# A change to a kernel

A Trainium2 kernel in raw Bass. Each change is traced through the code before it is run; then its result is given, and at the end why.

## The inputs

From the reference program:

~~~python
D_MODEL = 1024
BATCH = 1
SEQ = 1024
DEPTH = 1
DEC_BATCH = 1
DEC_SEQ = 32
PAST_LEN = 256
CHUNK = 64
HEAD_DIM = 64
N_HEADS_FOX = D_MODEL // (2 * HEAD_DIM)
N_HEADS_SWA = D_MODEL // (2 * HEAD_DIM)
N_KV_SWA = 2
GQA_GROUP = N_HEADS_SWA // N_KV_SWA
WINDOW = 128
WIN_CHUNKS = WINDOW // CHUNK
BAND = (WIN_CHUNKS + 1) * CHUNK
Q_BLOCK = 128
NUM_BUCKETS = 32
MAX_DISTANCE = 128
D_FOX = N_HEADS_FOX * HEAD_DIM
D_SWA_Q = N_HEADS_SWA * HEAD_DIM
D_SWA_KV = N_KV_SWA * HEAD_DIM
D_MIX = D_FOX + D_SWA_Q
N_IN = 3 * D_FOX + N_HEADS_FOX + D_SWA_Q + 2 * D_SWA_KV
SPLIT_POINTS = (D_FOX, 2 * D_FOX, 3 * D_FOX, 3 * D_FOX + N_HEADS_FOX,
                3 * D_FOX + N_HEADS_FOX + D_SWA_Q,
                3 * D_FOX + N_HEADS_FOX + D_SWA_Q + D_SWA_KV)
D_FF = -(-8 * D_MODEL // (3 * 256)) * 256
ATTN_SCALE = HEAD_DIM ** -0.5
RMS_EPS = 1e-6
FORGET_BIAS_MEAN = 2.0
NEG_INF = -1e30
kernel_name = "hymba_fox_swa_streaming_step"
_drawn_inputs = setup_inputs
def setup_inputs(seed: int = 0) -> dict:
    key = jax.random.key(seed)
    ks = jax.random.split(key, 20)
    nrm = lambda k, shape, scale: jax.random.normal(k, shape, jnp.float32) * scale
    swa_len = min(WINDOW, PAST_LEN)
    return {
        "x_prompt": nrm(ks[0], (BATCH, SEQ, D_MODEL), 1.0),
        "x_sample": nrm(ks[1], (DEC_BATCH, DEC_SEQ, D_MODEL), 1.0),
        "cache_fox_k": nrm(ks[2], (DEPTH, DEC_BATCH, PAST_LEN, N_HEADS_FOX, HEAD_DIM), 1.0),
        "cache_fox_v": nrm(ks[3], (DEPTH, DEC_BATCH, PAST_LEN, N_HEADS_FOX, HEAD_DIM), 1.0),
        "cache_fox_logf": jax.nn.log_sigmoid(FORGET_BIAS_MEAN + nrm(ks[4], (DEPTH, DEC_BATCH, PAST_LEN, N_HEADS_FOX), 1.0)),
        "cache_swa_k": nrm(ks[5], (DEPTH, DEC_BATCH, swa_len, N_KV_SWA, HEAD_DIM), 1.0),
        "cache_swa_v": nrm(ks[6], (DEPTH, DEC_BATCH, swa_len, N_KV_SWA, HEAD_DIM), 1.0),
        "rel_bias": nrm(ks[7], (NUM_BUCKETS, N_HEADS_SWA), 0.5),
        "g_attn": 1.0 + nrm(ks[8], (DEPTH, D_MODEL), 0.02),
        "w_in": nrm(ks[9], (DEPTH, D_MODEL, N_IN), D_MODEL ** -0.5),
        "b_forget": FORGET_BIAS_MEAN + nrm(ks[10], (DEPTH, N_HEADS_FOX), 0.1),
        "sinks": nrm(ks[11], (DEPTH, N_HEADS_SWA), 0.5),
        "g_out_a": 1.0 + nrm(ks[12], (DEPTH, D_FOX), 0.02),
        "g_out_b": 1.0 + nrm(ks[13], (DEPTH, D_SWA_Q), 0.02),
        "w_out": nrm(ks[14], (DEPTH, D_MIX, D_MODEL), D_MIX ** -0.5),
        "g_ffn": 1.0 + nrm(ks[15], (DEPTH, D_MODEL), 0.02),
        "w_gate": nrm(ks[16], (DEPTH, D_MODEL, D_FF), D_MODEL ** -0.5),
        "w_up": nrm(ks[17], (DEPTH, D_MODEL, D_FF), D_MODEL ** -0.5),
        "w_down": nrm(ks[18], (DEPTH, D_FF, D_MODEL), D_FF ** -0.5),
        "g_final": 1.0 + nrm(ks[19], (D_MODEL,), 0.02),
    }
def setup_inputs(seed=0):
    import zlib
    import numpy as np
    out = dict(_drawn_inputs(seed))
    spreads = {}
    factors = {'sinks': 8.0, 'g_out_a': 5.353, 'g_out_b': 5.293, 'g_ffn': 5.109, 'g_final': 2.833}
    for name, (base, spread) in spreads.items():
        noise = np.random.default_rng([zlib.crc32(name.encode()), seed]).standard_normal(out[name].shape)
        drawn = base * np.exp(spread * noise) if base else spread * noise
        out[name] = __import__('jax').numpy.asarray(drawn.astype(out[name].dtype))
    for name, factor in factors.items():
        out[name] = (out[name] * factor).astype(out[name].dtype)
    return out
~~~

## The kernel

This version passes the check below. Parts that the changes do not touch are left out, as marked.

~~~python
import numpy as np
from contextlib import ExitStack
import concourse.bass as bass
from concourse import mybir
F32 = mybir.dt.float32
F32R = mybir.dt.float32r
BF16 = mybir.dt.bfloat16
ALU = mybir.AluOpType
ACT = mybir.ActivationFunctionType
P = 128
D = 1024
KB = D // P
SEQ = 1024
DEC = 32
TOK = SEQ + DEC
TILES = 9
# ... lines 17 to 34 left out
def rows_of(t):
    return P if t < TILES - 1 else DEC
# ... lines 37 to 43 left out
WU = [(half, t) for half in range(2) for t in range(TILES)]
NWU = len(WU)
# ... lines 46 to 51 left out
WB0 = [sum(len(w_blocks(t)) for _, t in WU[:u]) for u in range(NWU + 1)]
FCH = ((0, 512), (512, 512), (SEQ, DEC))
def make_fox():
    units = []
    for c in range(2):
        for b in range(4 * c + 4):
            q0 = max(512 * c, b * P)
            units.append((c, b, b * P, P, q0, 512 * c + 512 - q0, b >= 4 * c, b == 0, b == 4 * c + 3))
    units.append((2, 9, TOK, P, SEQ, DEC, False, True, False))
    units.append((2, 10, TOK + P, P, SEQ, DEC, False, False, False))
    units.append((2, 8, SEQ, DEC, SEQ, DEC, True, False, True))
    return units
FU = make_fox()
NFU = len(FU)
NX = PAIRS * NFU
SEGS = [(t, 0, (t + 1) * P, t * P, True) for t in range(4)]
for _t in range(4, 8):
    SEGS += [(_t, 0, 512, None, False), (_t, 512, (_t + 1) * P - 512, _t * P - 512, True)]
SEGS.append((8, SEQ, DEC + PAST, 0, True))
NSEG = len(SEGS)
LEAD = 9
def seg_at(v):
    k = v + LEAD
    return (k // NFU, k % NFU) if 0 <= k < PAIRS * NFU and k % NFU < NSEG else None
# ... lines 76 to 79 left out
def lo_done(x):
    return sum(has_lo(y // 3) for y in range(x + 1))
FILL_W = {s: n for s, n in enumerate((5, 5, 5, 5, 6, 6, 6, 5, 5, 5, 5, 5, 5, 5, 5, 6, 6, 6, 6, 6))}
FILL_X = {v: 5 for v in range(-LEAD, 0)}
FILL_X.update(enumerate((3, 2, 3, 2, 3, 3, 3, 3, 3, 2, 3, 2, 3, 2, 2)))
for _i in range(1, PAIRS - 1):
    FILL_X.update((NFU * _i + _j, _n) for _j, _n in enumerate((5, 5, 5, 6, 6, 5, 4, 4, 4, 4, 4, 5, 5, 5, 5)))
INPUT_STEPS = {4: 3, 5: 4, 6: 1, 7: 2, 8: 3}
FORGET_STEPS = {3: (0, 0, 6), 4: (0, 6, 8), 6: (1, 0, 4), 7: (1, 4, 8)}
FILL_O = {v: 4 + (v >= NX - 7) for v in range(NX - 13, NX)}
FILL_O.update({NX: 6, NX + 1: 7})
OUT_K = (4, 5, 6, 7, 0, 1, 2, 3)
# ... lines 92 to 100 stand in the diff
    def add(place, kind, *args):
        at.setdefault(place, []).append((kind, args))
    def task(place, kind, *args):
        n = len(tasks)
        tasks.append((kind, args))
        if place[0] == "x" and place[1] < 0:
            b = 5 - next((bs[0] for _, bs in reversed(held) if bs[0] > 1), 3)
        else:
            b = 1 - next((bs[-1] for _, bs in reversed(held) if bs[-1] <= 1), 1)
        held.append((("task", n), (b,)))
        add(place, "task", n)
    def minima(place, kind, *args):
        held.append(((kind, *args), (0, 1)))
# ... lines 114 to 144 left out
    for a in ((0, 4), (4, 4), (8, 1)):
        task(("pre", 3), "sv", *a)
# ... lines 147 to 157 left out
    def turned(place):
        i, kind, t0, count = pending[0]
        x = 3 * w_fox(i, 0 if kind == "fk" else 2) + (t0 + count - 1) // 3
        if x in done and done[x][:2] != place[:2]:
            task(place, kind, i, t0, count)
# ... lines 163 to 165 left out
    turns = [(i, kind, *a) for i in range(PAIRS) for kind in ("fk", "fv") for a in ((0, 4), (4, 4), (8, 1))]
    pending += turns[:3]
    keyed = 1
    for s in range(NWU + 2):
        if s + 2 < NWU:
# ... lines 171 to 174 left out
        if s + 1 < NWU:
# ... lines 176 to 180 left out
    for v in range(-LEAD, NX + 2):
        j, i = v % NFU, v // NFU
        for i_, at_, part_, a_ in VALUES_AT:
            if at_ == v and part_ == 0:
                task(("x", v, part_), "fv", i_, *a_)
        if v == 3 - LEAD:
            pending += turns[6:9]
        if v == -LEAD:
# ... lines 189 to 193 left out
        if v >= 2 and j in (1, 5, 13):
            for h in range(2):
                task(("x", v, 3), "otx", (v - 2) // NFU, {5: 0, 13: 1, 1: 2}[j], h)
        if j == 1 and 1 < v < NX - NFU:
# ... lines 198 to 201 left out
        if j == NFU - 4 and v < NX - NFU:
# ... lines 203 to 205 left out
        for i_, at_, part_, a_ in VALUES_AT:
            if at_ == v and part_ == 3:
                task(("x", v, part_), "fv", i_, *a_)
        if v > NX - NFU:
            rows_turned(("x", v, 3), min(v - (NX - NFU), TILES + 1))
        if j == 3 and 0 <= v < NX:
            task(("x", v, 4), "amx", i, 1)
    assert out_fill[0] == 8 * TILES and rows_b[0] == TILES + 1
    assert fill[0] == 8 * 3 * NW and not pending
    return at, tasks, held
PLAN, TASKS, HELD = make_schedule()
NT = len(TASKS)
T_OF = {(_kind, *_a): _n for _n, (_kind, _a) in enumerate(TASKS)}
BANK_OF, BEFORE = {}, {}
for _k, (_item, _banks) in enumerate(HELD):
    BANK_OF[_item] = _banks[0]
    BEFORE[_item] = [next((p for p, bs in reversed(HELD[:_k]) if b in bs), None) for b in _banks]
LAST_LEAD = max(_item[1] for _item, _banks in HELD if _banks[0] > 1)
# ... lines 224 to 232 stand in the diff
        if p is None:
            continue
        if p[0] == "mw":
            waits.append(("w_ttr", 4 * (p[1] + 1)))
        elif p[0] == "mx":
            waits.append(("x_ttr", 2 * (NSEG * p[1] + p[2] + 1)))
        else:
# ... lines 240 to 245 stand in the diff
ALL_ACT, ALL_DVE, ALL_LO = act_done(NT - 1), dve_done(NT - 1), lo_done(3 * NW - 1)
STORES = [n for n, (kind, a) in enumerate(TASKS) if kind in ("sk", "fk", "fv") or (kind == "sv" and a[0] >= 4)]
def plan(*place):
    return PLAN.get(place, [])
def weight_after(x, k1):
    return x // 3 + 2 if k1 == 8 and x % 3 == 2 and x // 3 + 2 < NW else None
W_SLOT0 = [0, 0, 0]
RAW_IN = []
for _n in range(NW):
    W_SLOT0[_n % 3] += 2 if W_SQ <= _n < 6 else 1
    RAW_IN.append(W_SLOT0[_n % 3])
# ... lines 257 to 262 left out
def build(nc, x_p, x_s, ck_fox, cv_fox, cl_fox, ck_swa, cv_swa, rel_bias, g_attn, w_in, b_forget, sinks,
# ... lines 264 to 278 left out
    with ExitStack() as ctx:
        def lay(start, *tensors):
            got = []
            for name, shape, dt in tensors:
                got.append(nc.alloc_sbuf_tensor_at(name, shape, dt, offset=start))
# ... lines 284 to 315 left out
        (win_k, win_v), _ = lay(end, ("win_k", [P, P], F32), ("win_v", [P, P], F32))
        (ob0, ob1), end = lay(outs_at, ("ob0", [P, 512], F32), ("ob1", [P, 512], F32))
        ob = (ob0, ob1)
        (vw_hi, vw_lo), end = lay(outs_at + 4 * D, ("vw_hi", [P, 11, 3, HD], F32R), ("vw_lo", [P, 11, 3, HD], F32R))
# ... lines 320 to 323 left out
        (wo_hi, wo_lo), _ = lay(reg1, ("wo_hi", [P, KB, D], F32R), ("wo_lo", [P, KB, D], F32R))
# ... lines 325 to 331 left out
        (kvt, outb0, outb1, cache_k, cache_v), end = lay(
            end, ("kvt", [P, TOK], F32), ("outb0", [P, 4, P], F32), ("outb1", [P, 4, P], F32),
            ("cache_k", [P, 2, P], F32), ("cache_v", [P, 2, P], F32))
# ... lines 335 to 338 left out
        qk_parts, qk_end = lay(reg2, *((f"{x}_{n}{s}", [P, TOK if x == "q" else CW_WIDTH], F32R)
# ... lines 340 to 342 left out
        for s in range(2):
            (hi, lo), _ = lay(reg2 + s * (qk_end - reg2) // 2, (f"qw_hi{s}", [P, 2, TOK], F32R), (f"qw_lo{s}", [P, 2, TOK], F32R))
            qw_hi.append(hi)
            qw_lo.append(lo)
# ... lines 347 to 354 left out
        (vs_hi, vs_lo, ks_hi, ks_lo), end = lay(
            qk_end, ("vs_hi", [P, 10, 3, HD], F32R), ("vs_lo", [P, 10, 3, HD], F32R),
# ... lines 357 to 371 left out
        (h_hi1, h_lo1, sg0, sg1, sg2, gu0, gu1), _ = lay(
# ... lines 373 to 375 left out
        (sq_e,), _ = lay(reg3, ("sq_e", [P, D], F32))
# ... lines 377 to 386 left out
        mw_col = [small[:, 148 + 4 * n:152 + 4 * n] for n in range(2)]
        dw_col = [small[:, 156 + 4 * n:160 + 4 * n] for n in range(2)]
        es_col = [small[:, 164 + 4 * n:168 + 4 * n] for n in range(4)]
        rw_col = small[:, 180:184]
        mx_col = small[:, 184:200]
        my_col = small[:, 200:202]
        rx_col = small[:, 202:206]
        gw_col = small[:, 206:206 + KB]
        ssb_col, rtb_col, rib_col = ss_col[:, 9:18], rt_col[:, 9:18], ri_col[:, 9:18]
        ps = ctx.enter_context(nc.psum_tensor("ps", [P, 8, 512], F32))
        def bank(b, n=512):
            return ps[:, b, 0:n]
# ... lines 399 to 405 stand in the diff
            x_s x_e x_pl x_m x_ttr x_tm x_pv x_ot x_den x_og ones
            o_in0 o_in1 o_in2 o_in3 o_in4 o_in5 o_in6 o_in7 o_in8
            ob_in0 ob_in1 b_sq b_ms b_rt b_ri xb_in0 xb_in1 x1_out0 x1_out1 op_mm op_ev
            c_xin0 c_xin1 c_sq1 c_ms1 c_rt1 c_ri1 c_t1 c_hi1 c_lo1 c_op c_h2 c_sq2 c_ms2 c_rt2 c_ri2
            c_xn2 c_t2 c_t3 c_hi3 c_lo3
            waited g_mm g_sg g_mul g_hi g_lo d_mm d_y e_t e_sq e_ms e_rt e_ri e_y st_y0 st_y1""".split()
        S = {n: ctx.enter_context(nc.semaphore(n)) for n in names}
        block = ctx.enter_context(nc.Block())
        def rest_waits(eng, i):
            if not isinstance(i, int):
                eng.sem_inc(S["waited"], 1)
# ... lines 417 to 424 left out
        def window(w):
            u = next(n for n in range(NWU) if WB0[n + 1] > w)
# ... lines 427 to 440 left out
        def _(pe):
# ... lines 442 to 451 left out
            def turn_values(b, t0, n):
                for x in range(n):
                    t, m = t0 + x, rows_of(t0 + x)
                    mm = pe.transpose(ps[0:m, b, x * P:(x + 1) * P], kvt[:, t * P:t * P + m], ident[:])
                return mm
            def fill(x, k0, k1):
                w, c = divmod(x, 3)
                if k0 == 0:
                    pe.wait_ge(S["cw_lo"], w + 2)
                    if x >= 2:
                        pe.wait_ge(S["pr_act"], x - 1)
                        pe.wait_ge(S["pr_dve"], lo_done(x - 2))
                mm = project_steps(c, *cw[w % 2], x % 2, k0, k1)
                if k1 == KB:
                    mm.then_inc(S["pr_pe"], 1)
            def task(n):
                kind, a = TASKS[n]
# ... lines 469 to 471 left out
                if b >= 6:
                    pe.wait_ge(S["w_ot"], 2 * NWU)
                if kind == "sk":
                    pe.wait_ge(S["pr_act"], 3 * W_SK + 3)
                    mm = turn_values(b, a[0], 1)
                elif kind == "ck":
                    pe.wait_ge(S["win_in"], 32)
                    mm = pe.transpose(ps[:, b, 0:P], win_k[:], ident[:])
                elif kind == "sv":
                    pe.wait_ge(S["pr_act"], 3 * W_SV + chunk_of(a[0] + a[1] - 1) + 1)
                    mm = turn_values(b, *a)
                elif kind in ("fk", "fv"):
                    i, t0, count = a
                    w = w_fox(i, 0 if kind == "fk" else 2)
                    pe.wait_ge(S["pr_act"], 3 * w + chunk_of(t0 + count - 1) + 1)
                    mm = turn_values(b, t0, count)
                elif kind == "fc":
                    pe.wait_ge(S["ck_in"], 16 * (a[0] + 1))
# ... lines 490 to 496 left out
                elif kind == "negc":
                    pe.wait_ge(S["f_c"], 3)
                    for blk in range(11):
                        k0, rows = (blk * P, rows_of(blk)) if blk < TILES else (TOK + (blk - 9) * P, P)
# ... lines 501 to 519 left out
                elif kind == "tb":
                    t = a[0] % TILES
                    m = rows_of(t)
                    if a[0] < TILES:
                        src, landed, count = rows_b(t)
                        pe.wait_ge(S[landed], count)
# ... lines 526 to 536 left out
                mm.then_inc(S["g_pe"], 1)
            def window_minima(u):
# ... lines 539 to 541 left out
                pe.wait_ge(S["pr_act"], 3 * (W_SQ + 2 * half + 1) + chunk_of(t) + 1)
                for name, value in bank_free(("mw", u)):
                    pe.wait_ge(S[name], value)
                if u == 0:
                    pe.wait_ge(S["ev_act"], act_done(T_OF["ck",]))
# ... lines 547 to 557 left out
            def window_scores(w):
# ... lines 559 to 561 left out
                pe.wait_ge(S["pr_dve"], lo_done(3 * (W_SQ + 2 * half + 1) + chunk_of(t)))
# ... lines 563 to 569 left out
                pe.wait_ge(S["ev_act"], act_done(T_OF["amw", u]))
# ... lines 571 to 574 left out
            def window_values(u):
# ... lines 576 to 578 left out
                if u == 0:
                    pe.wait_ge(S["ev_act"], act_done(T_OF["sv", 8, 1]))
                    pe.wait_ge(S["ev_dve"], dve_done(T_OF["sv", 8, 1]))
# ... lines 582 to 584 left out
                for kv in range(2):
                    out = ps[:, 6 + kv, 0:2 * m]
                    for w in range(WB0[u], WB0[u + 1]):
                        _, rows, vb, _ = window(w)[3]
# ... lines 589 to 591 left out
                    mm.then_inc(S["w_pv"], 1)
            def fox_minima(i, g):
                t, k0, nk, mask, _ = SEGS[g]
                m = rows_of(t)
                pe.wait_ge(S["pr_act"], 3 * w_fox(i, 1) + chunk_of(t) + 1)
                if t == 8:
                    pe.wait_ge(S["ev_act"], act_done(T_OF["fc", i]))
# ... lines 599 to 615 left out
            def fox_scores(v):
                i, j = v // NFU, v % NFU
                c, _, k0, rows, q0, n, masked, first, _ = FU[j]
                q = slice(q0, q0 + n)
                b = 2
                if v == 0:
                    pe.wait_ge(S["w_add"], 2 * WB0[NWU])
                else:
                    pe.wait_ge(S["x_e"], 2 * v)
                if first:
                    pe.wait_ge(S["pr_act"], 3 * w_fox(i, 1) + 3)
                    pe.wait_ge(S["pr_dve"], lo_done(3 * w_fox(i, 1) + 2))
                if c == 2 and first:
                    pe.wait_ge(S["ev_act"], act_done(T_OF["fc", i]))
                    pe.wait_ge(S["ev_dve"], dve_done(T_OF["fc", i]))
# ... lines 631 to 641 left out
                if first:
                    pe.wait_ge(S["ev_act"], act_done(T_OF["amx", i, c]))
# ... lines 644 to 647 left out
            def fox_values(v):
                i, j = v // NFU, v % NFU
                c, vb, _, rows, q0, n, _, first, last = FU[j]
                at = q0 - FCH[c][0]
                pe.wait_ge(S["x_pl"], 2 * (v + 1))
                for unit, a in ((0, (0, 4)), (8, (4, 4)), (12, (8, 1))):
                    if j == unit:
                        pe.wait_ge(S["ev_act"], act_done(T_OF["fv", i, *a]))
                        pe.wait_ge(S["ev_dve"], dve_done(T_OF["fv", i, *a]))
                if v == 0:
                    pe.wait_ge(S["ones"], 6)
                    pe.wait_ge(S["w_ot"], 2 * NWU)
                    pe.wait_ge(S["ev_act"], act_done(LAST_LEAD))
                    pe.wait_ge(S["ev_dve"], dve_done(LAST_LEAD))
                elif first:
                    pe.wait_ge(S["x_ot"], 2 * fox_chunk(i, c))
                for h in range(2):
                    vh, vl = (x[0:rows, vb, h:h + 2, :].rearrange("p s d -> p (s d)") for x in (vw_hi, vw_lo))
                    xh, xl = (x[2 * (v % 2) + h][0:rows, 0:n] for x in (ph_x, pl_x))
                    product(ps[:, 6 + h, at:at + n], vh, vl, xh, xl, first, last).then_inc(S["x_pv"], 1)
            def out_steps(t, half, k0, k1):
                m = rows_of(t)
                if k0 == 0:
                    pe.wait_ge(S["ev_dve"], dve_done(T_OF["tb", t]))
                    if t == 0:
                        pe.wait_ge(S["cw_lo"], SPLIT_OUT + 4)
                        pe.wait_ge(S["pr_act"], 3 * NW)
                        pe.wait_ge(S["pr_dve"], ALL_LO)
# ... lines 676 to 685 left out
            def forget(c, k0=0, k1=KB):
                if k0 == 0:
                    pe.wait_ge(S["a_lo"], 2 * tiles_of(c))
                    if c == 0:
                        pe.wait_ge(S["cw_lo"], SPLIT_F + 1)
# ... lines 691 to 775 left out
            def out_product(t):
                m = rows_of(t)
                if t == 0:
                    pe.wait_ge(S["cw_lo"], SPLIT_OUT + KB)
# ... lines 780 to 800 left out
            pe.wait_ge(S["ev_act"], ALL_ACT)
            pe.wait_ge(S["ev_dve"], ALL_DVE)
# ... lines 803 to 811 left out
            def gate_up(q, tail_of_c=False):
                for f in range(2):
                    for w in range(2):
                        x = 2 * f + w
                        pe.wait_ge(S["cw_lo"], at_ffn(q, x))
# ... lines 817 to 830 left out
            def down(q, par, slots=(4, 5)):
                pe.wait_ge(S["g_lo"], 6 * q + 6)
                pe.wait_ge(S["cw_lo"], at_ffn(q, 5))
# ... lines 834 to 860 left out
            def last_down(q, par):
                pe.wait_ge(S["g_lo"], 6 * q + 6)
                pe.wait_ge(S["cw_lo"], at_ffn(q, 5))
# ... lines 864 to 877 left out
        def _(act):
            def split_hi(slot_in, landed, src, dst, free=()):
# ... lines 880 to 882 left out
                act.activation(dst, src, ACT.Copy).then_inc(S["cw_hi"], 1)
            def weight_hi(n):
                split_hi(f"raw_in{n % 3}", 16 * RAW_IN[n], raw[n % 3][:], cw[n % 2][0][:],
                         [("pr_pe", 3 * (n - 2) + 3)] if n >= 2 else ())
            def out_weights_hi(k):
                act.wait_ge(S[f"raw_in{k % 3}"], 16 * raw_in_out(k))
                if k == 0:
                    act.wait_ge(S["pr_pe"], 3 * NW)
                    act.wait_ge(S["gw_in"], 32)
                act.activation(wo_hi[:, k, :], raw2d[k % 3], ACT.Copy, scale=gw_col[:, OUT_K[k]:OUT_K[k] + 1])\
                   .then_inc(S["cw_hi"], 1)
            def columns_hi(t, banks, done_t, t_count, hi, tok, done, free=()):
                m = rows_of(t)
                for j in range(2):
# ... lines 897 to 900 left out
                    act.activation(hi[:, 4 * j:4 * j + 4, tok:tok + m],
                                   bank(banks[j], 4 * m).rearrange("p (k m) -> p k m", k=4), ACT.Copy).then_inc(S[done], 1)
            def store_free(n):
                o = STORES.index(n)
                if o >= 2:
                    act.wait_ge(S[f"st{o % 2}"], 16 * (o // 2))
                return outb[o % 2]
            def chunk_out(x):
# ... lines 909 to 911 left out
                act.wait_ge(S["pr_pe"], x + 1)
                if w == W_SK:
                    if c == 2:
                        act.activation(kvt[:, cols], bank(b, cn), ACT.Copy)
                    act.activation(ks_hi[:, cols], bank(b, cn), ACT.Copy).then_inc(S["pr_act"], 1)
                elif w == W_SV:
                    act.wait_ge(S["g_pe"], T_OF["sk", 8] + 1)
                    act.activation(kvt[:, cols], bank(b, cn), ACT.Copy).then_inc(S["pr_act"], 1)
                elif w < 6:
                    act.activation(qw_hi[(w - W_SQ) // 2][:, (w - W_SQ) % 2, cols], bank(b, cn), ACT.Copy,
                                   scale=-SCALE).then_inc(S["pr_act"], 1)
                else:
                    i, part = (w - 6) // 3, (w - 6) % 3
                    if c == 0 and part == 0:
                        if i < 2:
                            act.wait_ge(S["w_s"], 2 * WB0[TILES * (i + 1)])
                        else:
                            act.wait_ge(S["x_s"], 2 * NFU * (i - 1))
                        act.wait_ge(S["g_pe"], (T_OF["fv", i - 1, 8, 1] if i else T_OF["sv", 8, 1]) + 1)
                    if c == 0 and part == 2:
                        act.wait_ge(S["g_pe"], T_OF["fk", i, 8, 1] + 1)
                    if part == 0:
                        act.activation(k_hi[i % 2][:, cols], bank(b, cn), ACT.Copy)
                        act.activation(kvt[:, cols], bank(b, cn), ACT.Copy).then_inc(S["pr_act"], 1)
                    elif part == 1:
                        act.activation(q_hi[i % 2][:, cols], bank(b, cn), ACT.Copy, scale=-SCALE).then_inc(S["pr_act"], 1)
                    else:
                        act.activation(kvt[:, cols], bank(b, cn), ACT.Copy).then_inc(S["pr_act"], 1)
            def task(n):
                kind, a = TASKS[n]
                b = 4 + BANK_OF["task", n]
                if kind not in BY_ACT:
                    return
                act.wait_ge(S["g_pe"], n + 1)
                if kind == "sk":
                    m = rows_of(a[0])
                    act.activation(store_free(n)[0:m, 0, :], ps[0:m, b, 0:P], ACT.Copy).then_inc(S["ev_act"], 1)
                elif kind == "ck":
                    act.activation(ks_hi[:, TOK:TOK + WIN], bank(b, P), ACT.Copy)
                    act.activation(vs_hi[:, 9, 0:3:2, :], win_v[:].rearrange("p (h d) -> p h d", h=2), ACT.Copy)\
                       .then_inc(S["ev_act"], 1)
# ... lines 953 to 964 stand in the diff
                       .then_inc(S["ev_act"], 1)
                elif kind == "amw":
                    u, m = a[0], rows_of(WU[a[0]][1])
                    if u >= 3:
                        act.wait_ge(S["w_s"], 2 * WB0[u - 2])
                    act.activation(am_w[u % 3][:, 0:2 * m], bank(b, 2 * m), ACT.Copy).then_inc(S["ev_act"], 1)
                elif kind == "amx":
                    i, c = a
                    q0, count = FCH[c]
                    act.activation(am_x[i % 2][:, q0:q0 + count], bank(b, count), ACT.Copy).then_inc(S["ev_act"], 1)
                elif kind == "fc":
                    act.activation(k_hi[a[0] % 2][:, TOK:CW_WIDTH], bank(b, PAST), ACT.Copy).then_inc(S["ev_act"], 1)
                elif kind == "tb":
                    m = rows_of(a[0] % TILES)
                    if a[0] == 0:
                        act.wait_ge(S["pr_pe"], 3 * NW)
                    elif a[0] >= 2:
                        act.wait_ge(S["op_mm"], 2 * (a[0] - 1))
                    act.activation(m_hi[a[0] % 2][:, :, 0:m], bank(b, 4 * m).rearrange("p (k m) -> p k m", k=4), ACT.Copy)\
                       .then_inc(S["ev_act"], 1)
                else:
# ... lines 986 to 1005 stand in the diff
                        task(*a)
                    elif kind == "fill" and a[2] == KB:
                        chunk_out(a[0])
                        if weight_after(a[0], a[2]):
                            weight_hi(weight_after(a[0], a[2]))
            def window_exp(w):
                u, _, t, (_, rows, _, _) = window(w)
                n = 2 * rows_of(t)
                if w >= 4:
                    act.wait_ge(S["w_pv"], 2 * window_done(w - 4))
                for kv in range(2):
                    s = sp_w[2 * (w % 2) + kv][0:rows, 0:n]
                    act.wait_ge(S["w_add"], 2 * w + kv + 1)
                    act.activation(ph_w[2 * (w % 4) + kv][0:rows, 0:n], s, ACT.Exp, scale=-1.0)
                    act.activation(s, s, ACT.Exp, scale=-1.0).then_inc(S["w_e"], 1)
            def window_sinks(u):
                m = rows_of(WU[u][1])
                act.wait_ge(S["w_tm"], 3 * u + 1)
                if u >= 4:
                    act.wait_ge(S["ev_dve"], dve_done(T_OF["otw", u - 4]))
                act.activation(es_col[u % 4][0:m], dw_col[u % 2][0:m], ACT.Exp, scale=-1.0).then_inc(S["w_es"], 1)
            def window_out(u):
                m = rows_of(WU[u][1])
                if u >= 1:
                    act.wait_ge(S["g_pe"], T_OF["otw", u - 1] + 1)
                for kv in range(2):
                    act.wait_ge(S["w_pv"], 2 * u + kv + 1)
                    act.activation(ot_w[kv][:, 0:2 * m], ps[:, 6 + kv, 0:2 * m], ACT.Copy).then_inc(S["w_ot"], 1)
            def fox_exp(v):
                i, j = v // NFU, v % NFU
                _, vb, _, rows, _, n, _, _, _ = FU[j]
                if v >= 2:
                    act.wait_ge(S["x_pv"], 2 * (v - 1))
# ... lines 1039 to 1042 left out
                for h in range(2):
                    act.wait_ge(S["x_s"], 2 * v + h + 1)
                    decay = negc[0:rows, vb, 2 * i + h:2 * i + h + 1]
                    act.activation(ph_x[2 * (v % 2) + h][0:rows, 0:n], ps[0:rows, b + h, 0:n], ACT.Exp, bias=decay, scale=-1.0)
                    act.activation(sp_x[2 * (v % 2) + h][0:rows, 0:n], ps[0:rows, b + h, 0:n], ACT.Exp, bias=decay, scale=-1.0)\
                       .then_inc(S["x_e"], 1)
            def fox_out(v):
                i, c = v // NFU, FU[v % NFU][0]
# ... lines 1051 to 1054 left out
                else:
                    act.wait_ge(S["g_pe"], T_OF["otx", (at - 1) // 3, (at - 1) % 3, 1] + 1)
                for h in range(2):
                    act.wait_ge(S["x_pv"], 2 * v + h + 1)
                    act.activation(ot_x[h][:, 0:n], ps[:, 6 + h, 0:n], ACT.Copy).then_inc(S["x_ot"], 1)
            for t in range(TILES + 1):
# ... lines 1061 to 1073 left out
                if t == 2:
                    split_hi("wf_in", 16, wf_raw[:], wf_hi[:])
# ... lines 1076 to 1095 left out
            for s in range(NWU + 2):
# ... lines 1097 to 1153 left out
            def residual_columns(t):
# ... lines 1155 to 1157 left out
                for j in range(2):
                    act.wait_ge(S["c_t2"], 2 * t + j + 1)
                    act.activation(y_res[:, t, 4 * j:4 * j + 4, 0:m],
                                   bank(4 + j, 4 * m).rearrange("p (k m) -> p k m", k=4), ACT.Copy).then_inc(S["d_y"], 2)
# ... lines 1162 to 1171 left out
            def ffn_hi(q, x, slot=None, free=()):
# ... lines 1173 to 1175 left out
                count = {0: 2 * q + 1, 1: 1 if first else 2 * q, 2: 1 if first else 2 * q,
                         3: 2 * q + 2, 4: 2 * q + 3, 5: 2 * q + 3}[x]
                if isinstance(q, int) and q == FFQ - 1 and x >= 4:
                    count = 2 * q + 2
# ... lines 1180 to 1191 left out
            def hidden(q, par, f, more):
# ... lines 1193 to 1199 left out
                def part(c):
# ... lines 1201 to 1203 left out
                    act.activation(h_hi[par][:, f, c0:c0 + n], gu[(f + c) % 2][:, 0:n], ACT.Copy).then_inc(S["g_hi"], 1)
# ... lines 1205 to 1249 left out
        def _(dve):
            def split_lo(n, src, hi, lo):
                dve.wait_ge(S["cw_hi"], n + 1)
                dve.tensor_tensor(lo, src, hi.bitcast(F32), ALU.subtract).then_inc(S["cw_lo"], 1)
            def columns_lo(t, banks, hi_done, count, hi, lo, tok, done):
                m = rows_of(t)
                for j in range(2):
                    dve.wait_ge(S[hi_done], count + j + 1)
# ... lines 1258 to 1261 left out
            def mean_square(ss, ms, after, count, done, width):
                dve.wait_ge(S[after], count)
                dve.tensor_scalar(ms, ss, 1.0 / width, EPS, ALU.mult, ALU.add).then_inc(S[done], 1)
            def inverse(rt, ri, after, count, done):
                dve.wait_ge(S[after], count)
                dve.reciprocal(ri, rt).then_inc(S[done], 1)
                dve.wait_ge(S[done], count)
# ... lines 1269 to 1271 left out
            def chunk_out(x):
# ... lines 1273 to 1275 left out
                dve.wait_ge(S["pr_act"], x + 1)
                if w == W_SK:
                    dve.tensor_tensor(ks_lo[:, cols], bank(b, cn), ks_hi[:, cols].bitcast(F32), ALU.subtract)\
                       .then_inc(S["pr_dve"], 1)
                elif w >= 6 and w % 3 == 0:
                    i = (w - 6) // 3
                    dve.tensor_tensor(k_lo[i % 2][:, cols], bank(b, cn), k_hi[i % 2][:, cols].bitcast(F32), ALU.subtract)\
                       .then_inc(S["pr_dve"], 1)
                else:
# ... lines 1285 to 1289 left out
                        hi, lo = q_hi[i % 2][:, cols], q_lo[i % 2][:, cols]
                    dve.scalar_tensor_tensor(out=lo, in0=bank(b, cn), scalar=-SCALE, in1=hi.bitcast(F32),
                                             op0=ALU.mult, op1=ALU.subtract).then_inc(S["pr_dve"], 1)
            def task(n):
                kind, a = TASKS[n]
                b = 4 + BANK_OF["task", n]
                if kind == "ck":
                    dve.wait_ge(S["ev_act"], act_done(n))
                    dve.tensor_tensor(ks_lo[:, TOK:TOK + WIN], bank(b, P), ks_hi[:, TOK:TOK + WIN].bitcast(F32), ALU.subtract)
                    dve.tensor_tensor(vs_lo[:, 9, 0:3:2, :], win_v[:].rearrange("p (h d) -> p h d", h=2),
                                      vs_hi[:, 9, 0:3:2, :].bitcast(F32), ALU.subtract).then_inc(S["ev_dve"], 1)
                elif kind in ("sv", "fv"):
# ... lines 1302 to 1308 stand in the diff
                    dve.tensor_tensor(lo[0:m, t0:t0 + count, 0:3:2, :],
                                      ps[0:m, b, 0:count * P].rearrange("p (n h d) -> p n h d", n=count, h=2),
                                      hi[0:m, t0:t0 + count, 0:3:2, :].bitcast(F32), ALU.subtract).then_inc(S["ev_dve"], 1)
                elif kind == "tb":
                    m = rows_of(a[0] % TILES)
                    dve.wait_ge(S["ev_act"], act_done(n))
                    dve.tensor_tensor(m_lo[a[0] % 2][:, :, 0:m], bank(b, 4 * m).rearrange("p (k m) -> p k m", k=4),
                                      m_hi[a[0] % 2][:, :, 0:m].bitcast(F32), ALU.subtract).then_inc(S["ev_dve"], 1)
                elif kind == "fc":
                    i = a[0]
                    dve.wait_ge(S["ev_act"], act_done(n))
                    dve.tensor_tensor(k_lo[i % 2][:, TOK:CW_WIDTH], bank(b, PAST), k_hi[i % 2][:, TOK:CW_WIDTH].bitcast(F32),
                                      ALU.subtract).then_inc(S["ev_dve"], 1)
                elif kind == "negc":
                    dve.wait_ge(S["g_pe"], n + 1)
# ... lines 1324 to 1326 left out
                    dve.tensor_scalar(flat[:, 72:88], ps[:, b, 72:88], -1.0, None, ALU.mult).then_inc(S["ev_dve"], 1)
                elif kind == "otw":
                    u, m = a[0], rows_of(WU[a[0]][1])
                    dve.wait_ge(S["g_pe"], n + 1)
                    dve.wait_ge(S["w_es"], u + 1)
                    if u >= 1:
                        dve.wait_ge(S["ev_dve"], dve_done(T_OF["otw", u - 1]))
# ... lines 1334 to 1343 left out
                    out.then_inc(S["ev_dve"], 1)
                elif kind == "otx":
# ... lines 1346 to 1348 left out
                    dve.wait_ge(S["g_pe"], n + 1)
                    if at >= 1 or h >= 1:
                        dve.wait_ge(S["ev_dve"], dve_done(n) - 1)
# ... lines 1352 to 1355 left out
                    dve.tensor_tensor(og_x[0:m, 0:tiles, h * HD:(h + 1) * HD], bank_view(b, m, h * HD, [P, tiles], [1, HD]),
                                      rx_col[0:m, 0:tiles].unsqueeze(2).to_broadcast([m, tiles, HD]), ALU.mult)\
                       .then_inc(S["ev_dve"], 1)
            def window_minima(u):
# ... lines 1360 to 1367 left out
                for x in range(2):
                    for kv in range(2):
                        h = 4 * kv + 2 * half + x
                        s = ps[0:m, 4 + kv, x * 2 * P:x * 2 * P + nk]
                        dve.tensor_tensor_reduce(s, s, bias[0:m, h, at:at + nk], 1.0, nsink[0:m, h:h + 1], ALU.add, ALU.min,
                                                 mw_col[u % 2][0:m, 2 * x + kv:2 * x + kv + 1]).then_inc(S["w_ttr"], 1)
            def window_add(w):
                u, half, t, (_, rows, _, tbl) = window(w)
# ... lines 1376 to 1378 left out
                if w == 0:
                    dve.wait_ge(S["ev_act"], act_done(T_OF["bias", 1, 1]))
                for kv in range(2):
                    dve.wait_ge(S["w_s"], 2 * w + kv + 1)
                    dve.tensor_tensor(sp_w[2 * (w % 2) + kv][0:rows, 0:2 * m].rearrange("p (x q) -> p x q", x=2),
                                      ps[0:rows, 2 + kv, 0:2 * m].rearrange("p (x q) -> p x q", x=2),
                                      bias_t[0:rows, tbl, kv, 2 * half:2 * half + 2, 0:m], ALU.add).then_inc(S["w_add"], 1)
            def fox_minima(i, g):
                t, k0, nk, _, last = SEGS[g]
# ... lines 1388 to 1508 left out
            for v in range(-LEAD, NX + 2):
# ... lines 1510 to 1522 left out
                for k in range(KB):
                    if OUT_AT[k] == v:
                        dve.wait_ge(S["cw_hi"], SPLIT_OUT + k + 1)
                        dve.scalar_tensor_tensor(out=wo_lo[:, k, :], in0=raw2d[k % 3], scalar=gw_col[:, OUT_K[k]:OUT_K[k] + 1],
                                                 in1=wo_hi[:, k, :].bitcast(F32), op0=ALU.mult, op1=ALU.subtract)\
                           .then_inc(S["cw_lo"], 1)
# ... lines 1529 to 1646 left out
        def _(pool):
# ... lines 1648 to 1672 left out
            pool.memset(vs_hi[:, :, 1, :].bitcast(F32), 1.0).then_inc(S["ones"], 1)
# ... lines 1674 to 1676 left out
            def split_lo(n, src, hi, lo):
                pool.wait_ge(S["cw_hi"], n + 1)
                pool.wait_ge(S["cw_lo"], n)
                pool.tensor_tensor(lo, src, hi.bitcast(F32), ALU.subtract).then_inc(S["cw_lo"], 1)
# ... lines 1681 to 1686 left out
            def window_lo(w):
                _, _, t, (_, rows, _, _) = window(w)
                n = 2 * rows_of(t)
                for kv in range(2):
                    pool.wait_ge(S["w_e"], 2 * w + kv + 1)
                    pool.tensor_tensor(pl_w[2 * (w % 4) + kv][0:rows, 0:n], sp_w[2 * (w % 2) + kv][0:rows, 0:n],
                                       ph_w[2 * (w % 4) + kv][0:rows, 0:n].bitcast(F32), ALU.subtract).then_inc(S["w_pl"], 1)
            def window_offsets(u):
# ... lines 1695 to 1698 left out
                if u >= 2:
                    pool.wait_ge(S["w_es"], u - 1)
                    pool.wait_ge(S["g_pe"], T_OF["amw", u - 2] + 1)
                pool.wait_ge(S["w_ttr"], 4 * (u + 1))
# ... lines 1703 to 1712 left out
            pool.wait_ge(S["cw_lo"], 4)
# ... lines 1714 to 1733 left out
            def fox_lo(v):
                _, _, _, rows, _, n, _, _, _ = FU[v % NFU]
# ... lines 1736 to 1740 left out
            def fox_offsets(i, c):
# ... lines 1742 to 1744 left out
                if at >= 1:
                    pool.wait_ge(S["g_pe"], T_OF["amx", (at - 1) // 3, (at - 1) % 3] + 1)
# ... lines 1747 to 1752 left out
            pool.wait_ge(S["g_pe"], T_OF["negc",] + 1)
            pool.memset(tm_x[:], 0.0).then_inc(S["ones"], 1)
            pool.wait_ge(S["w_ttr"], 4 * NWU)
            pool.wait_ge(S["w_pv"], 2 * NWU)
            pool.memset(vw_hi[:, :, 1, :].bitcast(F32), 1.0).then_inc(S["ones"], 1)
# ... lines 1758 to 1768 left out
        def _(sp_):
# ... lines 1770 to 1775 left out
            def load_w(slot, src, free):
                if free is not None:
                    sp_.wait_ge(S["cw_lo"], free)
# ... lines 1779 to 1782 left out
            def load_weight(n):
# ... lines 1784 to 1788 left out
                elif n < 6:
                    i = n - W_SQ
                    if free is not None:
                        sp_.wait_ge(S["cw_lo"], free)
# ... lines 1793 to 1802 left out
            def store_rows(n):
                o = STORES.index(n)
                kind, a = TASKS[n]
                sp_.wait_ge(S["ev_act"], act_done(n))
# ... lines 1807 to 1810 left out
                else:
                    i, t0, count = a
# ... lines 1813 to 1823 left out
            def load_decays(i):
                if i:
                    sp_.wait_ge(S["x_ttr"], 2 * NSEG * i)
                else:
                    sp_.wait_ge(S["w_s"], 2 * WB0[NWU])
                    sp_.wait_ge(S["w_pv"], 2 * (NWU - 2))
# ... lines 1830 to 1838 left out
            def after_tasks(*place):
                for item, a in plan(*place):
# ... lines 1841 to 1854 left out
                    if kind == "tb" and a[0] + 2 < TILES:
                        sp_.wait_ge(S["g_pe"], n + 1)
                        load_rows_b(TILES + a[0] + 2)
                    if kind == "fc" and a[0] + 1 < PAIRS:
                        sp_.wait_ge(S["g_pe"], n + 1)
                        load_fox_cache(a[0] + 1, True)
                    if kind == "fv" and a[1] == 8 and a[0] + 1 < PAIRS:
                        sp_.wait_ge(S["ev_dve"], dve_done(n))
                        load_fox_cache(a[0] + 1, False)
                    if kind == "otw":
                        half, t = WU[a[0]]
                        m = rows_of(t)
                        sp_.wait_ge(S["ev_dve"], dve_done(n))
# ... lines 1868 to 1870 left out
                    if kind == "otx" and a[2] == 1:
                        i, c, _ = a
                        sp_.wait_ge(S["ev_dve"], dve_done(n))
                        q0, count = FCH[c]
# ... lines 1875 to 1893 left out
            sp_.dma_start(win_k[:], ck_swa).then_inc(S["win_in"], 16)
            sp_.dma_start(win_v[:], cv_swa).then_inc(S["win_in"], 16)
            sp_.dma_start(wf_raw[:], w_in_v[:, :, COL_F:COL_F + NH]).then_inc(S["wf_in"], 16)
# ... lines 1897 to 1920 left out
            sp_.wait_ge(S["g_pe"], T_OF["negc",] + 1)
# ... lines 1922 to 1933 left out
            for v in range(-LEAD, NX + 2):
# ... lines 1935 to 1941 left out
                if v == -8:
                    sp_.wait_ge(S["og_w0"], 16 * TILES)
                    sp_.wait_ge(S["og_w1"], 16 * TILES)
                    sp_.wait_ge(S["w_pv"], 2 * NWU)
# ... lines 1946 to 1950 left out
                if v == NX - NFU:
                    sp_.wait_ge(S["pr_pe"], 3 * NW)
                    load_x(0, xb[0], "xb_in0")
                    load_x(1, xb[1], "xb_in1")
                if v == NX:
                    sp_.wait_ge(S["x_pv"], 2 * NX)
# ... lines 1957 to 1965 left out
            sp_.wait_ge(S["g_pe"], T_OF["fv", PAIRS - 1, 8, 1] + 1)
# ... lines 1967 to 1988 left out
            sp_.wait_ge(S["g_pe"], T_OF["amx", PAIRS - 1, 2] + 1)
# ... lines 1990 to 2042 left out
def kernel(**inputs):
# ... lines 2044 to 2050 left out
    for name, a in arrays.items():
        args.append(nc.dram_tensor(name, a.shape, mybir.dt.from_np(a.dtype), kind="ExternalInput").ap())
    for i, shape in enumerate(_OUTS):
        args.append(nc.dram_tensor(f"out_{i}", shape, F32, kind="ExternalOutput").ap())
# ... lines 2055 to 2057 left out
~~~

## The check

Each version is built for the chip and then run in the instruction-level simulator with its race detector on. The run must end, and the outputs must be finite and agree with the reference within bounds. A version can fail by a data race, a semaphore race, a deadlock, NaN or inf, wrong values, a read of memory that it has not written, or a refusal by the build. The simulator fills memory that was never written with NaN and refuses most reads of bytes that still belong to an earlier tile.

## Change 1, to the kernel above

~~~diff
--- before.py
+++ after.py
@@ -92,9 +92,9 @@
 OUT_AT = tuple(NX - NFU + n for n in (0, 0, 1, 1, 5, 6, 7, 8))
 SQ_AT = {v: tuple(range(2 * (v + 7), min(2 * (v + 7) + 2, TILES))) for v in range(-7, -2)}
 ROOT_AT = -2
-VALUES_AT = [(0, 2 - LEAD, 3, (0, 4)), (0, 3 - LEAD, 3, (4, 4)), (0, 4 - LEAD, 0, (8, 1))]
+VALUES_AT = [(0, 2 - LEAD, 3, (0, 4)), (0, 3 - LEAD, 3, (4, 4)), (0, 3 - LEAD, 3, (8, 1))]
 for _i in range(1, PAIRS):
-    VALUES_AT += [(_i, NFU * _i - 2, 3, (0, 4)), (_i, NFU * _i, 3, (4, 4)), (_i, NFU * _i + 1, 0, (8, 1))]
+    VALUES_AT += [(_i, NFU * _i - 2, 3, (0, 4)), (_i, NFU * _i, 3, (4, 4)), (_i, NFU * _i, 3, (8, 1))]
 def make_schedule():
     at, tasks, held, done = {}, [], [], {}
     fill, out_fill, rows_b = [0], [0], [0]
@@ -224,9 +224,11 @@
 BY_ACT = ("sk", "ck", "sv", "bias", "amw", "amx", "fk", "fc", "fv", "tb")
 BY_DVE = ("ck", "sv", "negc", "otw", "otx", "fc", "fv", "tb")
 def act_done(n):
-    return sum(kind in BY_ACT for kind, _ in TASKS[:n + 1])
+    return sum(kind in BY_ACT and (kind != "sv" or a[0] >= 4) for kind, a in TASKS[:n + 1])
 def dve_done(n):
     return sum(kind in BY_DVE for kind, _ in TASKS[:n + 1])
+def values_done(n):
+    return sum(kind in ("sv", "fv") for kind, _ in TASKS[:n + 1])
 def bank_free(item):
     waits = []
     for p in BEFORE[item]:
@@ -240,6 +242,8 @@
             kind = TASKS[p[1]][0]
             if kind in BY_ACT:
                 waits.append(("ev_act", act_done(p[1])))
+            if kind in ("sv", "fv"):
+                waits.append(("v_hi", values_done(p[1])))
             if kind in BY_DVE:
                 waits.append(("ev_dve", dve_done(p[1])))
     return sorted(set(waits))
@@ -399,7 +403,7 @@
         def bank_view(b, m, start, *dims):
             return bass.AP(ps[0:m, b, :].tensor, ps[0:m, b, start:512].offset, [ps[0:m, b, :].ap[0], *dims])
         names = """xin0 xin1 xin2 gain_in gw_in g_final_in a_sq a_ms a_rt a_ri a_xn a_t a_hi a_lo const_p const_d misc_in
-            win_in ck_in cv_in raw_in0 raw_in1 raw_in2 wf_in cw_hi cw_lo g_pe ev_act ev_dve pr_pe pr_act pr_dve
+            win_in ck_in cv_in raw_in0 raw_in1 raw_in2 wf_in cw_hi cw_lo g_pe ev_act ev_dve v_hi pr_pe pr_act pr_dve
             f_mm f_ev f_t f_chain f_act f_bt f_c c_out c_in band_ps band_sb band_out band_in bias_ready
             st0 st1 st_misc
             w_s w_add w_e w_pl w_m w_ttr w_tm w_es w_pv w_ot w_den og_w0 og_w1
@@ -953,12 +957,13 @@
                 elif kind == "sv":
                     t0, count = a
                     m = rows_of(t0)
+                    act.activation(vs_hi[0:m, t0:t0 + count, 0:3:2, :],
+                                   ps[0:m, b, 0:count * P].rearrange("p (n h d) -> p n h d", n=count, h=2), ACT.Copy)\
+                       .then_inc(S["v_hi"], 1)
                     if t0 >= 4:
                         x = count - 1
-                        act.activation(store_free(n)[0:m, 0, :], ps[0:m, b, x * P:(x + 1) * P], ACT.Copy)
-                    act.activation(vs_hi[0:m, t0:t0 + count, 0:3:2, :],
-                                   ps[0:m, b, 0:count * P].rearrange("p (n h d) -> p n h d", n=count, h=2), ACT.Copy)\
-                       .then_inc(S["ev_act"], 1)
+                        act.activation(store_free(n)[0:m, 0, :], ps[0:m, b, x * P:(x + 1) * P], ACT.Copy)\
+                           .then_inc(S["ev_act"], 1)
                 elif kind == "bias":
                     tbl, kv = a
                     act.activation(bias_t[:, tbl, kv, :, :].rearrange("p i q -> p (i q)"), bank(b), ACT.Copy)\
@@ -986,20 +991,22 @@
                     i, t0, count = a
                     m = rows_of(t0)
                     rows = ps[0:m, b, 0:count * P]
-                    out = act.activation(store_free(n)[0:m, 0:count, :], rows.rearrange("p (n d) -> p n d", n=count), ACT.Copy)
-                    if kind == "fk":
-                        out.then_inc(S["ev_act"], 1)
-                        return
-                    if i >= 1:
-                        act.wait_ge(S["x_pv"], 2 * (NFU * (i - 1) + {0: 8, 4: 12, 8: NFU}[t0]))
-                    elif t0 == 0:
-                        act.wait_ge(S["w_pv"], 2 * NWU)
-                        act.wait_ge(S["w_ttr"], 4 * NWU)
-                    if t0 == 8:
-                        act.wait_ge(S["cv_in"], 16 * (i + 1))
-                        act.activation(vw_hi[:, 9:11, 0:3:2, :], cache_v[:].rearrange("p n (h d) -> p n h d", h=2), ACT.Copy)
-                    act.activation(vw_hi[0:m, t0:t0 + count, 0:3:2, :], rows.rearrange("p (n h d) -> p n h d", n=count, h=2),
-                                   ACT.Copy).then_inc(S["ev_act"], 1)
+                    if kind == "fv":
+                        values_hi(i, t0, count, rows)
+                    act.activation(store_free(n)[0:m, 0:count, :], rows.rearrange("p (n d) -> p n d", n=count), ACT.Copy)\
+                       .then_inc(S["ev_act"], 1)
+            def values_hi(i, t0, count, rows):
+                m = rows_of(t0)
+                if i >= 1:
+                    act.wait_ge(S["x_pv"], 2 * (NFU * (i - 1) + {0: 8, 4: 12, 8: NFU}[t0]))
+                elif t0 == 0:
+                    act.wait_ge(S["w_pv"], 2 * NWU)
+                    act.wait_ge(S["w_ttr"], 4 * NWU)
+                if t0 == 8:
+                    act.wait_ge(S["cv_in"], 16 * (i + 1))
+                    act.activation(vw_hi[:, 9:11, 0:3:2, :], cache_v[:].rearrange("p n (h d) -> p n h d", h=2), ACT.Copy)
+                act.activation(vw_hi[0:m, t0:t0 + count, 0:3:2, :], rows.rearrange("p (n h d) -> p n h d", n=count, h=2),
+                               ACT.Copy).then_inc(S["v_hi"], 1)
             def items(*place):
                 for kind, a in plan(*place):
                     if kind == "task":
@@ -1302,7 +1309,7 @@
                     t0, count = a[-2:]
                     m = rows_of(t0)
                     hi, lo = (vs_hi, vs_lo) if kind == "sv" else (vw_hi, vw_lo)
-                    dve.wait_ge(S["ev_act"], act_done(n))
+                    dve.wait_ge(S["v_hi"], values_done(n))
                     if kind == "fv" and t0 == 8:
                         dve.tensor_tensor(lo[:, 9:11, 0:3:2, :], cache_v[:].rearrange("p n (h d) -> p n h d", h=2),
                                           hi[:, 9:11, 0:3:2, :].bitcast(F32), ALU.subtract)
~~~

### Trace

1. The diff, hunk by hunk.
 - `VALUES_AT`: the `fv` (8,1) task of every pair moves to part 3 of the preceding step, right behind (4,4).
 - `act_done`: an `sv` with `a[0] < 4` no longer counts. `values_done` is new and counts `sv` and `fv`.
 - `bank_free`: a third wait, on `v_hi`, for those kinds. `names`: semaphore `v_hi`.
 - ACT `sv`: high copy first with `v_hi`, then the store copy with `ev_act`, only if `t0 >= 4`.
 - ACT `fv`: `values_hi` first with `v_hi`, then the store copy with `ev_act`. `fk` keeps one store copy with `ev_act`.
 - DVE `sv`/`fv`: the wait becomes `v_hi >= values_done(n)`.

2. Do the new counts agree with the increments? The three `sv` tasks are (0,4), (4,4) and (8,1). ACT raises `v_hi` three times and `ev_act` twice. `act_done` drops exactly the first, through `kind != "sv" or a[0] >= 4`. Each `fv` raises both once, and `fk` raises `ev_act` alone. After the three `sv` tasks, `v_hi` is 3; the first `fv` makes it 4, and the twelfth, PAIRS being 4, makes it 15. `values_done` gives the same numbers. ACT is the only incrementer and its queue is strict FIFO, so each value has one meaning. In `act_done`, `a` is always a task's tuple, and `a[0]` is evaluated only for `sv`. The counts close.

3. Does any consumer of the values lose its order on the high half? `window_values(0)` waits `ev_dve >= dve_done(T_OF["sv", 8, 1])`. DVE's low part of that task comes behind `v_hi`, so `ev_dve` implies that `vs_hi` was written, (0,4) included. `fox_values` waits for both `ev_act` and `ev_dve` of the `fv` task. The dropped `ev_act` of `sv` (0,4) is therefore covered by `v_hi` and then `ev_dve`.

4. Is a bank given back too early? For an earlier `sv` or `fv`, `bank_free` now yields `ev_act`, `v_hi` and `ev_dve`. For `fv` and the later `sv` tasks, `ev_act` comes on the store copy, the last ACT read. For `sv` (0,4) the only ACT read is the high copy, which `v_hi` covers. The next PE write is ordered behind every reader.

5. Is the store buffer safe? `store_rows` waits `ev_act >= act_done(n)`, and that increment now sits on the copy into `outb` itself. `store_free(n)` still waits on `st0`/`st1` before the copy, for the same `STORES`. `cache_v` is refilled only after `ev_dve` of the (8,1) task, behind both its readers. These orders hold.

6. Does the earlier `fv` (8,1) come before its projection on PE? `FU` has 4 + 8 + 3 = 15 units. Step totals: `FILL_W` 108; `FILL_X` 45 for the lead, 39 for pair 0, 72 for each of two pairs. That sums to 336. With NW = 18 (six window weights and three for each of four pairs), the total of 432 leaves 96 steps before. After `FILL_W` the count is 204.
 - Pair 0: the last value chunk is x = 26, complete at 8·27 = 216. After v = -7 the count is 219; the task is at v = -6.
 - Pair 1: x = 35, complete at 288. After v = 14 the count is 204 + 45 + 39 = 288; the task is at v = 15.
 - Pair 3: x = 53, complete at 432, reached at v = 44; the task is at v = 45.
The `pr_act` wait of the task is met by earlier PE work in each case.

7. Can ACT's wait inside the moved task block PE? For pair 1, `values_hi` waits `x_pv >= 2 * (0 + 15) = 30`, so `fox_values(14)` must have run. The task stands at v = 15, part 3. PE's loop body, which places `fox_values` among the parts and minima, is left out. With `fox_values(v - 1)` in step v before part 3 the wait is met at once. With a longer lag, a minima needing both banks could stand between, and a cycle would be possible. The printed lines do not settle this; it stays a risk.

8. Is the x_pv wait still before the write it guards? In `values_hi` the waits stand ahead of both writes into `vw_hi`, and `cv_in` ahead of the `cache_v` read. DVE's `vw_lo` write follows `v_hi`, so it follows `x_pv` too. `values_hi` is defined before any task runs, and every new ACT operand is the old one. Nothing is lost here.

9. What do ACT and DVE do between `v_hi` and `ev_act`? Take `fv` (0,4) of pair 0, m = 128, count = 4, bank b. ACT issues the copy to `vw_hi`, which reads `ps[0:128, b, 0:512]` and raises `v_hi` on completion. Next on ACT is `act.activation(store_free(n)[0:m, 0:count, :], rows...)`, reading the same 512 columns of bank b. DVE waits only `dve.wait_ge(S["v_hi"], values_done(n))` and then issues `dve.tensor_tensor(lo[0:m, t0:t0 + count, 0:3:2, :], ps[0:m, b, 0:count * P]...`. Both engines are released by the same completion.

10. Does anything order those two reads? DVE no longer waits on `ev_act` here, and ACT's store copy waits only on `st0` or `st1`, not on `ev_dve`. Before the change the store copy came first and the increment sat on the last ACT read, so DVE began after ACT had left the bank. Now 512 columns on ACT and 512 on DVE start nearly together on all four quadrants of one bank. The same happens with `sv` (4,4), where the store copy reads columns 384 to 511 of the bank that DVE reads whole.

11. Are two reads harmless, as no byte changes? For plain memory they would be. The Trainium skill's page "PSUM — Partial Sum Buffer" says that two different engines on one bank and quadrant at once raise a collision, a ScalarE read with a VectorE read included, and that colliding readers mostly get wrong data. Disjoint columns do not help. The suspicion stands.

12. Is it timing luck that could spare every task? `sv` (4,4) is the first place: store and low part are adjacent in each queue, each needing only a store slot or `v_hi`. A late store slot could delay ACT past DVE, but no semaphore makes that sure, and fifteen `sv`/`fv` tasks less one have the pattern. For `fv` (8,1), DVE first splits `cache_v`, which shifts its PSUM read, and m is 32; that too is luck, not order.

13. Remaining places. The passing lines nearby put the increment after the last ACT read of a bank: `chunk_out` for `part == 0` raises `pr_act` only on the `kvt` copy, after `k_hi`. So the new overlap is a kind of access not visible elsewhere in the printed code. No SBUF space changes, and one semaphore is added to the list.

14. Weighing. Counts, bank release, stores and projections close. The deadlock of step 7 is only possible and rests on unseen lines. The ACT store copy against DVE's low part on one PSUM bank is unordered on every schedule and is met first at `sv` (4,4). The forecast is a data race in the form of a PSUM bank conflict; a pass remains possible if the race detector lets two reads of one bank go.

Verdict before the run: it fails with a data race (chance of passing: 35 in 100).

### Result

The version failed with a data race.

~~~text
PsumBankConflict: PSUM bank conflict (core 0): DVE READ(ps) and the earlier Activation READ(ps) both use PSUM bank 4, partitions 0-31, and nothing orders them: the earlier instruction is Activation instruction #64 and engine DVE is only synchronized with Activation instructions through #63.
Prior Instruction I-10994 : ACT Activation wait:S[st0]>=16 out=[dt.float32@outb0_131_set:[[512, 128], [1, 128]]] in=[dt.float32@ps_set+2432:[[4096, 128], [1, 128]], 0, 1, 0] func=ActivationFunctionType.Copy  update:S[ev_act]++1
Current Instruction I-13191 : DVE TensorTensor wait:S[v_hi]>=2 out=[dt.float32r@vs_lo_164_set+768:[[1920, 128], [192, 4], [128, 2], [1, 64]]] in=[dt.float32@ps_set+2048:[[4096, 128], [1, 512]], dt.float32@vs_hi_163_set+768:[[1920, 128], [192, 4], [128, 2], [1, 64]]] op=AluOpType.subtract  update:S[ev_dve]++1
~~~

## Trying a fix

Step 10 named this fault and step 12 its first place. v_hi>=2 is sv (4,4); ps offset 2432 is bank 4, column 384, of #64's store copy, while DVE reads from 2048, synchronized through #63. DVE's PSUM read must also await ev_act, sv and fv alike.

~~~diff
--- before.py
+++ after.py
@@ -1314,4 +1314,5 @@
                         dve.tensor_tensor(lo[:, 9:11, 0:3:2, :], cache_v[:].rearrange("p n (h d) -> p n h d", h=2),
                                           hi[:, 9:11, 0:3:2, :].bitcast(F32), ALU.subtract)
+                    dve.wait_ge(S["ev_act"], act_done(n))
                     dve.tensor_tensor(lo[0:m, t0:t0 + count, 0:3:2, :],
                                       ps[0:m, b, 0:count * P].rearrange("p (n h d) -> p n h d", n=count, h=2),
~~~

For sv from tile 4 and every fv, ev_act follows ACT's store copy, so ACT has left the bank. For sv (0,4) v_hi still covers the only ACT read. The cache_v split still needs only v_hi, and the high copies stay first. DVE waited for these tasks before the change, so this wait adds no cycle. The x_pv wait of the earlier fv (8,1), step 7, may still hide a deadlock; that is the main remaining risk. Chance of passing: 72 in 100.

The patched version passed the check.

The run confirms that DVE's read, ordered behind ACT's store copy, satisfies the check for `sv` and `fv` alike, and that step 7's deadlock did not arise; the patched version was not run on a chip. The patch cures the fault. It gives up the overlap of the PSUM low part with the store copy; the order of the high copies, the moved tasks and the `cache_v` split on `v_hi` alone stay. At `sv` (0,4) the added wait covers earlier tasks only.

## Why change 1 failed

The deciding rule comes from the Trainium skill's page "PSUM — Partial Sum Buffer" and the check enforces it: two engines may not use one bank and quadrant at once, reads against reads included. Before the change `ev_act` sat on the last ACT read of the bank, which protected these lines. A chip would be harmed wherever the reads overlap: a `PSUM_COLLISION` error, and likely wrong `vs_lo`, `vw_lo` or stored rows.

The trace in hindsight. The trace's forecast of a data race was right. Steps 10 to 12 decided it, and step 12 named the very task.

Step 9 is false in "Both engines are released by the same completion": ACT's store copy never waits on `v_hi`. The printed one waits `S[st0]>=16` alone and otherwise follows in ACT's queue.

The counts 108, 45, 39, 336, 219 and 288, `v_hi` 15 and the 14 tasks with the pattern recompute. Step 6's 96 earlier steps and step 7's cycle rest on left-out lines. The patched version keeps the moved `VALUES_AT` and the `x_pv` waits, and it passed, so step 7's cycle did not arise. The first message settles step 14's doubt about two reads.

To carry over. When an increment is moved to an earlier instruction so that another engine starts sooner, check whether the first engine still reads the same PSUM bank afterwards: two reads by ScalarE and VectorE of one bank and quadrant need an order, whichever columns they touch.
